# A change to a kernel

A Trainium2 kernel in Tile. Each change is traced through the code before it is run; then its result is given, and at the end why.

## The reference

~~~python
import numpy as np
def setup_inputs():
    return {
        "x": np.random.randn(8192, 8192).astype(np.float32),
    }
def reference(x: np.ndarray) -> np.ndarray:
    a, b = np.split(x, 2, axis=-1)
    return a * (1 / (1 + np.exp(-b)))
import numpy as _np_drawn
_drawn = setup_inputs
def setup_inputs():
    _np_drawn.random.seed(32211537)
    return _drawn()
~~~

## The kernel

This version passes the check below.

~~~python
from contextlib import ExitStack
import concourse.bass as bass
import concourse.tile as tile
from concourse import mybir
from concourse._compat import with_exitstack
P = 128
R = 2
SLOTS = 2
QUARTERS = [slice(k * 1024, (k + 1) * 1024) for k in range(4)]
HALVES = [slice(0, 2048), slice(2048, 4096)]
class _Program:
    def __init__(self, nc, x, out):
        self.nc = nc
        fp32 = mybir.dt.float32
        n_rows, n_cols = x.shape
        self.half = n_cols // 2
        self.n_tiles = n_rows // (P * R) + 1
        bounds = [0, *range(P, n_rows, P * R), n_rows]
        self.r = [(b - a) // P for a, b in zip(bounds, bounds[1:])]
        per = lambda t: [t[a:b].rearrange("(p r) m -> p (r m)", p=P) for a, b in zip(bounds, bounds[1:])]
        self.x, self.out = per(x), per(out)
        self.xs = [nc.alloc_sbuf_tensor(f"x_sb{s}", [P, R * n_cols], fp32).ap() for s in range(SLOTS)]
        self.os = [nc.alloc_sbuf_tensor(f"o_sb{s}", [P, R * self.half], fp32).ap() for s in range(SLOTS)]
        self.loaded = [nc.alloc_semaphore(f"loaded{s}") for s in range(SLOTS)]
        self.ready = [nc.alloc_semaphore(f"ready{s}") for s in range(SLOTS)]
        self.product = nc.alloc_semaphore("product")
        self.sigmoid = nc.alloc_semaphore("sigmoid")
        self.arrived = nc.alloc_semaphore("arrived")
        self.last = nc.alloc_semaphore("last")
        self.to_ready, self.stored = [0] * SLOTS, [0] * SLOTS
        self.products = self.sigmoids = self.lasts = 0
        self.done = {}
    def load(self, i):
        s = i % SLOTS
        ins = self.nc.sync.dma_start(out=self.xs[s][:, : self.r[i] * 2 * self.half], in_=self.x[i])
        ins.then_inc(self.loaded[s], 16)
        if i >= SLOTS:
            ins._wait_ge(self.product, self.done[i - SLOTS])
        return ins
    def work(self, i, pieces):
        nc, s = self.nc, i % SLOTS
        rows = self.xs[s].rearrange("p (r h m) -> p r h m", r=R, h=2)
        packed = self.os[s].rearrange("p (r m) -> p r m", r=R)
        waits = []
        for k, (r, c) in enumerate(pieces):
            b = rows[:, r, 1, c]
            sig = nc.scalar.activation(out=b, in_=b, func=mybir.ActivationFunctionType.Sigmoid)
            if k == 0:
                sig._wait_ge(self.loaded[s], 16 * (i // SLOTS + 1))
                self.to_ready[s] += 1 + self.stored[s]
                waits.append((self.ready[s], self.to_ready[s]))
                sig.then_inc(self.ready[s], 1)
                self.stored[s] = 0
            else:
                self.sigmoids += 1
                waits.append((self.sigmoid, self.sigmoids))
                sig.then_inc(self.sigmoid, 1)
        for (r, c), wait in zip(pieces, waits):
            mul = nc.vector.tensor_mul(out=packed[:, r, c], in0=rows[:, r, 0, c], in1=rows[:, r, 1, c])
            mul._wait_ge(*wait)
            mul.then_inc(self.product, 1)
            self.products += 1
        self.done[i] = self.products
    def store(self, i, lo=0, hi=None, products=None):
        s, final = i % SLOTS, i == self.n_tiles - 1
        hi = self.r[i] * self.half if hi is None else hi
        queue = self.nc.sync if final else self.nc.scalar
        ins = queue.dma_start(out=self.out[i][:, lo:hi], in_=self.os[s][:, lo:hi])
        ins._wait_ge(self.product, self.done[i] if products is None else products)
        if final:
            self.lasts += 16
            ins.then_inc(self.last, 16)
        else:
            self.stored[s] += 16
            ins.then_inc(self.ready[s], 16)
        return ins
    def trace(self):
        n, half = self.n_tiles, self.half
        one = slice(0, 1)
        whole = [(slice(0, R), slice(0, half))]
        fourths = [(slice(r, r + 1), c) for r in range(R) for c in HALVES]
        works = {0: [(one, c) for c in (QUARTERS[0], QUARTERS[1], HALVES[1])], 1: fourths,
                 n - 2: fourths, n - 1: [(one, c) for c in QUARTERS]}
        self.load(1)
        for i in range(n):
            self.work(i, works.get(i, whole))
            if i + SLOTS < n:
                self.load(i + SLOTS)
            self.store(i)
    def close(self):
        nc, s = self.nc, (self.n_tiles - 2) % SLOTS
        for engine in (nc.scalar, nc.vector, nc.sync):
            engine.drain().then_inc(self.arrived, 1)
        nc.gpsimd.wait_ge(self.arrived, 3)
        nc.gpsimd.wait_ge(self.ready[s], self.to_ready[s] + self.stored[s])
        ids = sorted(h.num for h in (*self.loaded, *self.ready, self.product, self.sigmoid, self.arrived))
        assert ids == list(range(ids[0], ids[-1] + 1)) and self.last.num not in ids
        nc.gpsimd.sem_clear(range(ids[0], ids[-1] + 1))
        nc.gpsimd.drain()
        nc.sync.wait_ge(self.last, self.lasts).then_inc(self.last, -self.lasts)
def _launch_early(nc):
    SP = mybir.EngineType.SP
    entry, body = (b.instructions for b in nc.main_func.blocks[:2])
    load = next(i for i in body if i.engine == SP and i.opcode == "DMACopy")
    assert not load.sync_info.on_wait
    body.remove(load)
    where = next(k for k, i in enumerate(entry) if i.engine == SP and i.opcode == "Drain")
    entry.insert(where, load)
@with_exitstack
def kernel_body(
    ctx: ExitStack,
    tc: tile.TileContext,
    x: bass.AP,
    out: bass.AP,
):
    nc = tc.nc
    prog = _Program(nc, x, out)
    tc.info.no_tile_sem_insts.add(prog.load(0).ins.name)
    tc.close()
    tc.compile()
    _launch_early(nc)
    prog.trace()
    prog.close()
_INS = ['x']
_OUTS = [((8192, 4096), 'float32')]
def kernel(**inputs):
    import numpy as _np
    import concourse.bacc as _bacc
    import concourse.tile as _tile
    from concourse import mybir as _mybir
    from concourse.bass_utils import run_bass_kernel_spmd as _run
    nc = _bacc.Bacc("TRN2", target_bir_lowering=False, num_devices=1)
    arrays, args = {}, []
    for name in _INS:
        a = _np.ascontiguousarray(inputs[name])
        if a.dtype.kind in "iu":
            a = a.astype(_np.int64)
        arrays[f"in_{name}_dram"] = a
        args.append(nc.dram_tensor(f"in_{name}_dram", a.shape, _mybir.dt.from_np(a.dtype), kind="ExternalInput").ap())
    for i, (shape, dtype) in enumerate(_OUTS):
        dt = _mybir.dt.from_np(_np.dtype(dtype))
        args.append(nc.dram_tensor(f"out_{i}_dram", shape, dt, kind="ExternalOutput").ap())
    with _tile.TileContext(nc) as tc:
        kernel_body(tc, *args)
    r = _run(nc, [arrays], core_ids=[0])
    got = tuple(r.results[0][f"out_{i}_dram"] for i in range(len(_OUTS)))
    return got[0]
~~~

## The check

Each version is built for the chip and then run in the instruction-level simulator with its race detector on. The run must end, and the outputs must be finite and agree with the reference within bounds. A version can fail by a data race, a semaphore race, a deadlock, NaN or inf, wrong values, a read of memory that it has not written, or a refusal by the build. The simulator fills memory that was never written with NaN and refuses most reads of bytes that still belong to an earlier tile. Tile gives a tile its slot at its first write; tiles of one tag take their slots in the order in which the code first writes them, while other ready work may be reordered; a deadlock over slots is found when the kernel is built. The race detector takes semaphore waits and drains, with what follows from them, as order. Queue order serves between TensorE's matmuls and transposes, except in the row-tile case below; on another engine it does not order a compute instruction's write after an earlier compute instruction's read, whatever the distance. It also counts as data races, when nothing orders them, two engines on one PSUM bank and 32-partition quadrant, reads included; two matmuls from different row tiles of one tiling mode into one bank and quadrant; and two Pool instructions in which different Q7 cores both read or both write the same 16 partitions, the cores being counted from each operand's start partition. A wait on an engine's compute instruction covers its earlier compute instructions. Most reads of SBUF or PSUM bytes last written under another tensor's name are refused, padding included.

## Change 1, to the kernel above

~~~diff
--- before.py
+++ after.py
@@ -5,99 +5,128 @@
 from concourse._compat import with_exitstack
 P = 128
 R = 2
-SLOTS = 2
+HALF = 4096
 QUARTERS = [slice(k * 1024, (k + 1) * 1024) for k in range(4)]
 HALVES = [slice(0, 2048), slice(2048, 4096)]
+GROUPS = 14
+A, B, C = range(3)
 class _Program:
     def __init__(self, nc, x, out):
         self.nc = nc
         fp32 = mybir.dt.float32
         n_rows, n_cols = x.shape
-        self.half = n_cols // 2
-        self.n_tiles = n_rows // (P * R) + 1
-        bounds = [0, *range(P, n_rows, P * R), n_rows]
-        self.r = [(b - a) // P for a, b in zip(bounds, bounds[1:])]
-        per = lambda t: [t[a:b].rearrange("(p r) m -> p (r m)", p=P) for a, b in zip(bounds, bounds[1:])]
-        self.x, self.out = per(x), per(out)
-        self.xs = [nc.alloc_sbuf_tensor(f"x_sb{s}", [P, R * n_cols], fp32).ap() for s in range(SLOTS)]
-        self.os = [nc.alloc_sbuf_tensor(f"o_sb{s}", [P, R * self.half], fp32).ap() for s in range(SLOTS)]
-        self.loaded = [nc.alloc_semaphore(f"loaded{s}") for s in range(SLOTS)]
-        self.ready = [nc.alloc_semaphore(f"ready{s}") for s in range(SLOTS)]
+        assert n_cols == 2 * HALF and n_rows == 2 * P + 4 * P * GROUPS + 6 * P
+        self.slots = [nc.alloc_sbuf_tensor(f"slot{s}", [P, R * n_cols], fp32).ap() for s in range(3)]
+        self.loaded = [nc.alloc_semaphore(f"loaded{s}") for s in range(3)]
+        self.stored = [nc.alloc_semaphore(f"stored{s}") for s in range(3)]
         self.product = nc.alloc_semaphore("product")
         self.sigmoid = nc.alloc_semaphore("sigmoid")
+        self.drained = nc.alloc_semaphore("drained")
         self.arrived = nc.alloc_semaphore("arrived")
         self.last = nc.alloc_semaphore("last")
-        self.to_ready, self.stored = [0] * SLOTS, [0] * SLOTS
-        self.products = self.sigmoids = self.lasts = 0
-        self.done = {}
-    def load(self, i):
-        s = i % SLOTS
-        ins = self.nc.sync.dma_start(out=self.xs[s][:, : self.r[i] * 2 * self.half], in_=self.x[i])
+        self.loads, self.stores = [0] * 3, [0] * 3
+        self.products = self.sigmoids = self.drains = 0
+        def rows(t, lo, r):
+            return t[lo : lo + r * P].rearrange("(p r) m -> p (r m)", p=P)
+        tail = P + 4 * P * GROUPS
+        cut = lambda t: (
+            rows(t, 0, 1),
+            [rows(t, P + 4 * P * g, 4) for g in range(GROUPS)],
+            [rows(t, tail + 2 * P * k, 2) for k in range(3)],
+            rows(t, n_rows - P, 1),
+        )
+        (self.x_first, self.x_groups, self.x_tiles, self.x_last) = cut(x)
+        (self.o_first, self.o_groups, self.o_tiles, self.o_last) = cut(out)
+    def load(self, s, x, at=0, wait=None):
+        n = x.shape[1]
+        ins = self.nc.sync.dma_start(out=self.slots[s][:, at : at + n], in_=x)
         ins.then_inc(self.loaded[s], 16)
-        if i >= SLOTS:
-            ins._wait_ge(self.product, self.done[i - SLOTS])
+        self.loads[s] += 16
+        if wait:
+            ins._wait_ge(*wait)
         return ins
-    def work(self, i, pieces):
-        nc, s = self.nc, i % SLOTS
-        rows = self.xs[s].rearrange("p (r h m) -> p r h m", r=R, h=2)
-        packed = self.os[s].rearrange("p (r m) -> p r m", r=R)
-        waits = []
+    def work(self, s, pieces, to=None, at=0, to_at=0, signal=None):
+        nc = self.nc
+        n_rows = (self.slots[s].shape[1] - at) // (2 * HALF)
+        rows = self.slots[s][:, at:].rearrange("p (r h m) -> p r h m", r=n_rows, h=2)
+        packed = self.slots[s if to is None else to][:, to_at : to_at + n_rows * HALF]
+        packed = packed.rearrange("p (r m) -> p r m", r=n_rows)
+        first = self.sigmoids
         for k, (r, c) in enumerate(pieces):
-            b = rows[:, r, 1, c]
-            sig = nc.scalar.activation(out=b, in_=b, func=mybir.ActivationFunctionType.Sigmoid)
+            gate = rows[:, r, 1, c]
+            sig = nc.scalar.activation(out=gate, in_=gate, func=mybir.ActivationFunctionType.Sigmoid)
             if k == 0:
-                sig._wait_ge(self.loaded[s], 16 * (i // SLOTS + 1))
-                self.to_ready[s] += 1 + self.stored[s]
-                waits.append((self.ready[s], self.to_ready[s]))
-                sig.then_inc(self.ready[s], 1)
-                self.stored[s] = 0
+                sig._wait_ge(self.loaded[s], self.loads[s])
+            sig.then_inc(self.sigmoid, 1)
+            self.sigmoids += 1
+        for k, (r, c) in enumerate(pieces):
+            mul = nc.vector.tensor_mul(out=packed[:, r, c], in0=rows[:, r, 0, c], in1=rows[:, r, 1, c])
+            mul._wait_ge(self.sigmoid, first + k + 1)
+            if signal is None:
+                mul.then_inc(self.product, 1)
+                self.products += 1
             else:
-                self.sigmoids += 1
-                waits.append((self.sigmoid, self.sigmoids))
-                sig.then_inc(self.sigmoid, 1)
-        for (r, c), wait in zip(pieces, waits):
-            mul = nc.vector.tensor_mul(out=packed[:, r, c], in0=rows[:, r, 0, c], in1=rows[:, r, 1, c])
-            mul._wait_ge(*wait)
-            mul.then_inc(self.product, 1)
-            self.products += 1
-        self.done[i] = self.products
-    def store(self, i, lo=0, hi=None, products=None):
-        s, final = i % SLOTS, i == self.n_tiles - 1
-        hi = self.r[i] * self.half if hi is None else hi
-        queue = self.nc.sync if final else self.nc.scalar
-        ins = queue.dma_start(out=self.out[i][:, lo:hi], in_=self.os[s][:, lo:hi])
-        ins._wait_ge(self.product, self.done[i] if products is None else products)
-        if final:
-            self.lasts += 16
+                mul.then_inc(self.loaded[signal], 1)
+                self.loads[signal] += 1
+    def store(self, queue, s, out, at=0, products=None, last=False, **options):
+        n = out.shape[1]
+        ins = queue.dma_start(out=out, in_=self.slots[s][:, at : at + n], **options)
+        ins._wait_ge(self.product, self.products if products is None else products)
+        if last:
             ins.then_inc(self.last, 16)
+        elif queue is self.nc.gpsimd:
+            ins.then_inc(self.stored[s], 16)
+            self.stores[s] += 16
         else:
-            self.stored[s] += 16
-            ins.then_inc(self.ready[s], 16)
-        return ins
+            ins.then_inc(self.drained, 16)
+            self.drains += 16
     def trace(self):
-        n, half = self.n_tiles, self.half
+        nc = self.nc
         one = slice(0, 1)
-        whole = [(slice(0, R), slice(0, half))]
-        fourths = [(slice(r, r + 1), c) for r in range(R) for c in HALVES]
-        works = {0: [(one, c) for c in (QUARTERS[0], QUARTERS[1], HALVES[1])], 1: fourths,
-                 n - 2: fourths, n - 1: [(one, c) for c in QUARTERS]}
-        self.load(1)
-        for i in range(n):
-            self.work(i, works.get(i, whole))
-            if i + SLOTS < n:
-                self.load(i + SLOTS)
-            self.store(i)
+        pair = [(slice(0, R), slice(0, HALF))]
+        halves = [(slice(0, R), c) for c in HALVES]
+        pairs = [(x[:, : 4 * HALF], x[:, 4 * HALF :]) for x in self.x_groups]
+        half = 2 * HALF
+        self.load(A, pairs[0][0])
+        self.load(B, pairs[0][1])
+        self.work(C, [(one, c) for c in (QUARTERS[0], QUARTERS[1], HALVES[1])])
+        self.store(nc.scalar, C, self.o_first)
+        home, other = A, C
+        pairs.append(self.x_tiles)
+        for g in range(GROUPS):
+            self.work(home, pair, signal=B)
+            self.load(other, pairs[g + 1][0], wait=(self.stored[other], self.stores[other]) if g else (self.drained, 16))
+            self.work(B, pair, to=home, to_at=half)
+            self.load(B, pairs[g + 1][1], wait=(self.product, self.products))
+            self.store(nc.gpsimd, home, self.o_groups[g], single_packet=True)
+            home, other = other, home
+        self.work(home, halves)
+        self.load(other, self.x_tiles[2], wait=(self.stored[other], self.stores[other]))
+        self.load(home, self.x_last, at=half, wait=(self.product, self.products))
+        self.store(nc.scalar, home, self.o_tiles[0])
+        self.work(B, halves)
+        self.store(nc.scalar, B, self.o_tiles[1])
+        self.work(other, halves)
+        self.store(nc.scalar, other, self.o_tiles[2])
+        self.work(home, [(one, c) for c in HALVES], at=half, to_at=half)
+        for k, c in enumerate(HALVES):
+            self.store(nc.sync, home, self.o_last[:, c], half + c.start, self.products - 1 + k, last=True)
     def close(self):
-        nc, s = self.nc, (self.n_tiles - 2) % SLOTS
+        nc = self.nc
         for engine in (nc.scalar, nc.vector, nc.sync):
             engine.drain().then_inc(self.arrived, 1)
         nc.gpsimd.wait_ge(self.arrived, 3)
-        nc.gpsimd.wait_ge(self.ready[s], self.to_ready[s] + self.stored[s])
-        ids = sorted(h.num for h in (*self.loaded, *self.ready, self.product, self.sigmoid, self.arrived))
+        for s in (A, C):
+            nc.gpsimd.wait_ge(self.stored[s], self.stores[s])
+        nc.gpsimd.wait_ge(self.drained, self.drains)
+        ids = sorted(
+            h.num for h in (*self.loaded, *self.stored, self.drained, self.product, self.sigmoid, self.arrived)
+        )
         assert ids == list(range(ids[0], ids[-1] + 1)) and self.last.num not in ids
+        nc.gpsimd.dma_reset(range(ids[0], ids[-1] + 1))
         nc.gpsimd.sem_clear(range(ids[0], ids[-1] + 1))
         nc.gpsimd.drain()
-        nc.sync.wait_ge(self.last, self.lasts).then_inc(self.last, -self.lasts)
+        nc.sync.wait_ge(self.last, 32).then_inc(self.last, -32)
 def _launch_early(nc):
     SP = mybir.EngineType.SP
     entry, body = (b.instructions for b in nc.main_func.blocks[:2])
@@ -115,7 +144,7 @@
 ):
     nc = tc.nc
     prog = _Program(nc, x, out)
-    tc.info.no_tile_sem_insts.add(prog.load(0).ins.name)
+    tc.info.no_tile_sem_insts.add(prog.load(C, prog.x_first).ins.name)
     tc.close()
     tc.compile()
     _launch_early(nc)
~~~

### Trace

1. The diff, hunk by hunk.
- Constants: `SLOTS` goes; `HALF = 4096`, `GROUPS = 14`, slots `A, B, C` = 0, 1, 2.
- `__init__`: three tensors `slot0..2` of [128, 16384] fp32 replace `xs` and `os`; semaphores `loaded[3]`, `stored[3]`, `drained` are new; DRAM is cut into first, 14 groups, 3 tiles, last.
- `load`: takes slot, offset, one optional wait; adds 16 to `loaded[s]`.
- `work`: products go into a slot (`to`, `to_at`); with `signal` the mul increments `loaded[signal]`.
- `store`: queue is an argument; GpSimd stores increment `stored[s]`, others `drained` or `last`.
- `trace`: new schedule with `home`/`other` rotation and `single_packet=True`.
- `close`: waits on `stored[A]`, `stored[C]`, `drained`; adds `dma_reset`; `last` is 32.
- `kernel_body`: the early load is `load(C, x_first)`.

2. Shapes. 256 + 7168 + 768 = 8192, so the assert holds. `tail` = 128 + 7168 = 7296; tiles end at 8064; `x_last` is 8064..8192. A group is [128, 32768], halved at `4 * HALF` = 16384, one slot each. `o_groups[g]` is [128, 16384]: products of rows 0,1 at 0:8192 and rows 2,3 at 8192:16384. The rows match.

3. Space. 3 × 16384 × 4 = 196608 bytes per partition. The passing version holds 2 × 65536 + 2 × 32768 = 196608. The total is equal.

4. First tile. `work(C, ...)` covers columns 0:1024, 1024:2048, 2048:4096 of row 0. Only C[0:8192] is loaded and only that is read. Each mul has `out` equal to `in0` exactly. Sigmoids 1..3, products 1..3. The store waits `product >= 3` and brings `drained` to 16.

5. In-place pair. In `work(home, pair, signal=B)`, `packed` is home[0:8192]. Row 0 writes 0:4096 from a0 (0:4096) and b0 (4096:8192). Row 1 writes 4096:8192 from a1 (8192:12288) and b1 (12288:16384). Is b0 overwritten before it is read? Within one ascending instruction b0 is consumed during row 0 and overwritten during row 1. The Trainium skill, "VectorE: DVE Perf Modes", ties the split-order hazard to the two-port modes and states that `tensor_tensor` cannot use them; fp32 runs at 1×. The values hold. Whether the builder accepts a partial overlap is not printed.

6. Trip g=0: home=A, other=C.
- Sigmoid 4 waits `loaded[A] >= 16`; its mul waits `sigmoid >= 4` and adds 1 to `loaded[B]`; `loads[B]` = 17.
- `load(C, ...)` waits `drained >= 16`; that store waited on product 3, so C is free. Only one DMA has touched `drained` so far.
- Sigmoid 5 on B waits `loaded[B] >= 17`. The increments available are 16 from the load and 1 from the mul; the next B load needs product 4, which follows this sigmoid. So 17 needs both.
- Mul 5 writes A[8192:16384], which the A mul read as a1, b1. Queue order does not count here. The chain is A mul → `loaded[B]` 17 → sigmoid 5 → `sigmoid >= 5`. That chain orders the write.
- `load(B)` and the GpSimd store both wait `product >= 4`, which covers both muls. `stores[A]` = 16.

7. Trips 1, 7, 13. In g=1 home=C, sigmoid waits `loaded[C] >= 32`; `load(A)` waits `stored[A] >= 16`; B waits 17 + 16 + 1 = 34. Could the C mul's +1 land on `loaded[B]` before the wait for 17 passed? It follows sigmoid 6, which is issued after sigmoid 5 passed that wait. Whether the detector sees this as order: the load of C (wait `drained`) does not carry it, but a wait on sigmoid 6 covers sigmoid 5, and the mul waits `sigmoid >= 6`. Covered. In g=7 home=C, B waits 17 × 8 = 136, `load(A)` waits `stored[A] >= 64`. In g=13 B waits 238, `load(A, x_tiles[0])` waits `stored[A] >= 112`, `load(B, x_tiles[1])` waits product 17. Each slot semaphore has one DMA in flight. After the swap home=A, other=C.

8. Tail, `work(home, halves)` with pieces `(slice(0, R), c)`. Piece 0, columns 0:2048: sigmoid on A[4096:6144] and A[12288:14336]; the mul writes A[0:2048] and A[4096:6144]. Piece 1: sigmoid on A[6144:8192] and A[14336:16384]; the mul writes A[2048:4096] and A[6144:8192]. Does mul 0 touch bytes of sigmoid 1 or mul 1? Its footprint is columns 0:2048 of each 4096 block, disjoint from piece 1. No conflict arises.

9. `load(home, x_last, at=half)` writes A[8192:16384] after `product >= 19`; a1 and b1 are consumed by then. The store of `o_tiles[0]` reads A[0:8192], disjoint. `load(C, x_tiles[2])` waits `stored[C] >= 112`, seven stores for odd g. `work(B, halves)` waits `loaded[B] >= 254` and writes B[0:8192], freshly loaded. `work(other, halves)` waits on `loads[C]` = 16 × 9 = 144.

10. Deadlock? The ScalarE queue holds: sigmoids A, store (product 19), sigmoids B, store (21), sigmoids C, store (23), last sigmoids. Each store waits on muls whose sigmoids precede it. SP holds load C, load A, then stores waiting on products 24 and 25. On GpSimd each store waits on a product that needs only earlier stores. No cycle forms.

11. Last tile. `at=half` gives `n_rows` = 1; `packed` is A[8192:12288], equal to a. Products 24, 25; stores wait `25 - 1 + k` = 24, 25 and read `half + c.start`, 2048 wide. `last` reaches 32, and only the full 32 is waited for.

12. `close`. `stored[A]` = `stored[C]` = 112, `drained` = 16 × 4 = 64, three stores sharing it with only the total awaited. The earlier wait for `drained >= 16` is ordered before those stores through the C load, its sigmoid and the products. Semaphores are allocated loaded, stored, product, sigmoid, drained, arrived, then last; if numbers follow allocation the range is contiguous. The clear follows the three drains and the waits on `stored[A]`, `stored[C]` and `drained`, and every load was awaited by a sigmoid. `stored[B]` is unused.

13. New calls. `dma_reset` and `single_packet=True` are defined in lines not printed. Each GpSimd store has 128 rows of 65536 bytes; "DMA: Bandwidth & Descriptors" gives a packet ceiling of 64 descriptors, and a 128-partition transfer puts 8 rows on each engine. How rows are cut and what the option does, the Trainium skill does not say. GpSimd may issue a plain SBUF to DRAM copy. A semaphore mixing DMA and engine increments, `loaded[B]`, is exact by step 6.

14. Weighing. No printed line shows a race, a bad count or an unwritten read. The riskiest new access is the B mul writing home[8192:16384], closed by `mul.then_inc(self.loaded[signal], 1)` with `sig._wait_ge(self.loaded[s], self.loads[s])`. The remaining risks are a build refusal of `single_packet`, `dma_reset` or the overlapping mul, none shown by the printed lines. The forecast is a pass.

Verdict before the run: it passes the check (chance of passing: 70 in 100).

### Result

The version passed the check. It also gave the right result on a Trainium2 chip.

## Why change 1 passed

A near version failed with a semaphore race:

~~~text
SemaphoreRace: Pool (I-222) drains, which waits for semaphore $103  to reach 112, the software DGE's count for the DMAs it queued on it, but the semaphore is at 0 after being decremented or cleared by Pool (I-221) without a dma_reset: on hardware Pool is still waiting (dma_reset the semaphore before clearing it).
~~~

From that version to this one:

~~~diff
--- before.py
+++ after.py
@@ -124,4 +124,5 @@
         )
         assert ids == list(range(ids[0], ids[-1] + 1)) and self.last.num not in ids
+        nc.gpsimd.dma_reset(range(ids[0], ids[-1] + 1))
         nc.gpsimd.sem_clear(range(ids[0], ids[-1] + 1))
         nc.gpsimd.drain()
~~~

The change moves the 14 group stores to the GpSimd queue: `self.store(nc.gpsimd, home, self.o_groups[g], single_packet=True)`. Each adds 16 to `stored[home]`. `home` is A on seven trips and C on seven, so both semaphores end at 7 × 16 = 112.

The place closest to breaking is `close`, where `sem_clear` zeroes these semaphores and `nc.gpsimd.drain()` follows. The deciding rule comes from the message: an `nc.gpsimd.drain()` waits for a semaphore to reach the software DGE's count for the DMAs Pool queued on it, so a clear of that semaphore before that drain needs a `dma_reset` first.

The near version lacks `nc.gpsimd.dma_reset(range(ids[0], ids[-1] + 1))`. There the clear (I-221) leaves $103 at 0 and the drain (I-222) waits for 112. $103 is likely `stored[A]` or `stored[C]`; the message does not name it. The earlier `wait_ge(self.stored[s], self.stores[s])` stands in both versions and does not help. The reset range contains `stored`, which keeps this version right. The message says Pool would still be waiting on hardware; that is not run.

The original kernel has the same clear and drain without a reset. It was protected because its DMAs were issued from `nc.sync` and `nc.scalar`, so Pool had queued none.

The trace in hindsight. One detail of step 1 is false: the `loaded` semaphores are not new, since the first kernel already allocates two of them and the change makes them three. The counts hold on recount: 136, 238, 254, 144, 112, 64, products 17 to 25. Steps 6 and 7 decided the data ordering correctly through `loaded[B]`.

The trace did not reach the role of `dma_reset`. Step 12 checked what precedes the clear but not the `nc.gpsimd.drain()` after it, and steps 13 and 14 listed the call only as a build risk.

Step 5 (acceptance of the overlapping mul), step 12 (contiguous semaphore numbers) and step 13 (`dma_reset`, `single_packet=True`) rested on left-out lines. The pass settles that the build accepts all of them, and the chip run gave right values for these inputs.

To carry over. When a change moves DMAs onto the GpSimd queue in a kernel that clears its own semaphores and then drains GpSimd, check that a `dma_reset` covering those DMAs' semaphores comes before `sem_clear`.
